# A change to a kernel

A Trainium2 kernel in raw Bass. Each change is traced through the code before it is run; then its result is given, and at the end why.

## The inputs

From the reference program:

~~~python
D_MODEL = 2048
BATCH = 1
SEQ = 256
DEPTH = 1
CHUNK = 64
EPS = 1e-6
S5_GROUPS = 32
S5_GROUP_DIM = 16
S5_WIDTH = S5_GROUPS * S5_GROUP_DIM
S5_STATE = 64
S5_DT_MIN = 1e-3
S5_DT_MAX = 1e-1
HG_HEADS = 6
HG_DK = 128
HG_DV = 128
HG_KEY_WIDTH = HG_HEADS * HG_DK
HG_WIDTH = HG_HEADS * HG_DV
ML_HEADS = 4
ML_DH = 192
ML_WIDTH = ML_HEADS * ML_DH
ML_CONV = 4
MIX_WIDTH = S5_WIDTH + HG_WIDTH + ML_WIDTH
N_BRANCH = 3
FFN_DIM = 5632
FFN_CONV = 3
IN_WIDTHS = (S5_WIDTH,
             HG_KEY_WIDTH, HG_KEY_WIDTH,
             HG_WIDTH, HG_WIDTH,
             ML_WIDTH, ML_WIDTH, ML_WIDTH,
             ML_HEADS, ML_HEADS,
             N_BRANCH * D_MODEL)
IN_TOTAL = 12040
_first_inputs = first_inputs
_narrow_inputs = first_inputs
MLA_HEADS = 8
Q_LORA = 512
KV_LORA = 512
QK_NOPE = 128
QK_ROPE = 64
V_DIM = 128
ROPE_THETA = 10000.0
Q_BLOCK = 128
DIL_HEADS = 8
DIL_DIM = 128
DIL_PATTERNS = ((128, 1), (512, 4), (2048, 16))
DIL_BLOCK = 64
N_BRANCH_2 = 2
def setup_inputs(seed=0):
    out = dict(first_inputs(seed))
    for name, value in second_inputs(seed + 1).items():
        if name != "x":
            out[name + "_2"] = value
    return out
def setup_inputs(seed=0):
    import zlib
    import numpy as np
    out = dict(_drawn_inputs(seed))
    spreads = {}
    factors = {'g_mix_2': 8.0,
     'b_gate_2': 8.0,
     'g_cq_2': 8.0,
     'w_uq_2': 8.0,
     'g_ckv_2': 8.0,
     'w_ukv_2': 6.286,
     'g_q_nope_2': 8.0,
     'g_q_rope_2': 8.0,
     'g_k_nope_2': 8.0,
     'g_k_rope_2': 8.0,
     'g_q_dil_2': 64.0,
     'g_k_dil_2': 64.0,
     'w_o_mla_2': 6.285,
     'g_ffn_2': 29.765}
    for name, (base, spread) in spreads.items():
        noise = np.random.default_rng([zlib.crc32(name.encode()), seed]).standard_normal(out[name].shape)
        drawn = base * np.exp(spread * noise) if base else spread * noise
        out[name] = __import__('jax').numpy.asarray(drawn.astype(out[name].dtype))
    for name, factor in factors.items():
        out[name] = (out[name] * factor).astype(out[name].dtype)
    return out
~~~

## The kernel

This version passes the check below. Parts that the changes do not touch are left out, as marked.

~~~python
from contextlib import ExitStack
import numpy as np
import concourse.bass as bass
from concourse import mybir
F32 = mybir.dt.float32
R32 = mybir.dt.float32r
I32 = mybir.dt.int32
ALU = mybir.AluOpType
ACT = mybir.ActivationFunctionType
AX = mybir.AxisListType
P = 128
T = 256
TB = T // P
D = 2048
KT = D // P
EPS = 1e-6
RING = 4
UNIT = KT * P
AHEAD = 2
# ... lines 20 to 33 left out
SPLIT_UP = 34
# ... lines 35 to 61 left out
GATES, HALF = 48, UNIT // 2
# ... lines 63 to 67 left out
def gate_tile(c):
    for first, last, at in ((0, 20, 62), (20, 38, 28), (38, 46, 82), (46, 48, 90)):
        if first <= c < last:
            return at + c - first
GATE_TILE = {gate_of(c): gate_tile(c) for c in range(GATES)}
# ... lines 73 to 76 left out
        self.sem, self.base, self.i, self.per, self.k = sem, 0, None, 0, 0
    def add(self, n=1):
        self.k += n
    def value(self):
        if self.i is None or self.per == 0:
            return self.base + self.k
        return self.i * self.per + (self.base + self.k)
# ... lines 84 to 91 left out
        self.landed, self.rounded, self.lowered, self.consumed, self.drained = (
            [Count(s) for s in sems] for sems in (landed, rounded, lowered, consumed, drained))
    def next(self, drained=True, split=False):
# ... lines 95 to 97 left out
        before, free = self.consumed[s].value(), self.drained[s].value()
# ... lines 99 to 115 left out
    def skip(self, n, drained=True, split=False):
# ... lines 117 to 131 left out
def build(nc, t, out):
    with ExitStack() as ctx:
        def sb(name, shape, dt=F32):
            return ctx.enter_context(nc.sbuf_tensor(name, shape, dt))
        def alias(name, base, shape, at=0, more=0):
            return nc.alloc_sbuf_tensor_at(name, shape, R32, offset=base + at * T * 4 + more)
        ring = sb("ring", [P, RING, UNIT])
        ring_base = nc.sbuf_base - RING * UNIT * 4
        xT = sb("xT", [P, KT, T])
        hT = sb("hT", [P, KT, T])
        hT_base = nc.sbuf_base - KT * T * 4
        vec = sb("vec", [P, VCOLS])
        cst = sb("cst", [P, 3, P])
        pick = sb("pick", [P, 3, 2 * HEADS - 1])
        w_if = sb("w_if", [P, KT, 32 + ML])
        ones = sb("ones", [P, P])
        acol = sb("acol", [P, TB, ML])
        lb = sb("lb", [P, 4, HG])
        s5c = sb("s5c", [P, 16, S5_STATES])
        s5p = sb("s5p", [P, S5_STEPS, 2, S5_STATES])
        small = sb("small", [P, 2, 8])
        xms = sb("xms", [P, T])
        xrs = sb("xrs", [P, T])
        xtmp = sb("xtmp", [P, T])
        sb("arena_pad", [P, -nc.sbuf_base % 128 // 4])
        ARENA = nc.sbuf_bytes_remaining // 4 // 16 * 16
        arena = sb("arena", [P, ARENA])
        arena_base = nc.sbuf_base - ARENA * 4
        def tiles(at, n):
            assert at + n * T <= ARENA, (at + n * T, ARENA)
            return arena[:, at:at + n * T].rearrange("p (k t) -> p k t", t=T)
        w_low = alias("w_low", ring_base, [P, RING, UNIT])
        w_high = alias("w_high", arena_base, [P, RING, UNIT], 94, W_SHIFT)
        mix_high, mix_low = (alias(f"mix_{n}", arena_base, [P, KT, T], a) for n, a in (("high", 46), ("low", 62)))
        in2_early = alias("in2_early", hT_base, [P, 8, 2, T])
        in2_mid = alias("in2_mid", arena_base, [P, 3, 2, T], 88)
        in2_next = alias("in2_next", arena_base, [P, 1, 2, T], 127)
        in2_late = alias("in2_late", arena_base, [P, KT - LATE, 2, T], 0)
        in2 = [part[:, k] for part, n in ((in2_early, 8), (in2_mid, 3), (in2_next, 1), (in2_late, KT - LATE))
               for k in range(n)]
        in2_high, in2_low = [x[:, 0] for x in in2], [x[:, 1] for x in in2]
        out_both = alias("out_both", arena_base, [P, 2, KT, T], 46)
        out_high, out_low = out_both[:, 0], out_both[:, 1]
# ... lines 175 to 180 stand in the diff
        y2_all, y2_band = alias("y2_all", arena_base, [P, HEADS, T], 0), alias("y2_band", arena_base, [P, HEADS, T], 26)
        y2_low = alias("y2_low", arena_base, [P, 26, T], 0)
        up_early, up_late = alias("up_early", hT_base, [P, 8, 2, T]), alias("up_late", arena_base, [P, 8, 2, T], 78)
        ups = [part[:, k] for part in (up_early, up_late) for k in range(8)]
        acts_both = alias("acts_both", arena_base, [P, 2, FF_TILES, T], 0)
        acts_low, acts_high = acts_both[:, 0], acts_both[:, 1]
        MT = tiles(0, M_TILES)
        VN = arena[:, 34 * T:46 * T].rearrange("p (b h c) -> p b h c", b=TB, c=P)
        W = 94 * T
        CONV, CA, QH, KH = tiles(78 * T, 6), MT[:, CX0:CX0 + 6], tiles(W + 6 * T, 6), tiles(W + 12 * T, 6)
        rows = arena[0:ML, W + 18 * T:W + 24 * T].rearrange("p (k t) -> p k t", t=T)
        MB, TH = tiles(W + 24 * T, 4), tiles(W + 28 * T, 4)
        PM = arena[:, W:W + 6 * T].rearrange("p (h c) -> p h c", h=ML)
        HH, MSQ = CA, QH
        HK, HPR, HX1 = tiles(W, 6), tiles(W + 6 * T, 6), tiles(W + 12 * T, 6)
        HX0, HF, HQ = MT[:, CX0:CX0 + 6], MT[:, F0:F0 + 6], MT[:, Q0:Q0 + 6]
        PD = tiles(W + 18 * T, 6)
        PO = arena[:, W + 24 * T:W + 27 * T].rearrange("p (h c) -> p h c", h=HG)
        hmask = arena[:, W + 33 * T:W + 37 * T].bitcast(I32).rearrange("p (l c) -> p l c", l=8)
        HO, HSQ = HX1, HX0
        SR, SI = tiles(W, 4), tiles(W + 4 * T, 4)
        turns = [(tiles(82 * T, 4), tiles(86 * T, 4))] + [(tiles(W + 16 * T, 4), tiles(W + 20 * T, 4))] * 3
        tmp_r, tmp_i = tiles(W + 24 * T, 4), tiles(W + 28 * T, 4)
        GA = tiles(W + 33 * T, 4)
        s5_b, s5_c = arena[:, 12 * T:16 * T], arena[:, W + 12 * T:W + 16 * T]
        c_re, c_im, c_new, c_tmp = (arena[:, a * T:(a + 2) * T].rearrange("p (n c) -> p n c", c=S5_ROWS)
                                    for a in (106, 108, 102, 104))
        powers = arena[:, 90 * T:94 * T].rearrange("p (j n a) -> p j n a", j=4, a=S5_SIDE)
        ACTS = tiles(0, FF_TILES)
        cv = tiles(127 * T, 4)
        sum2, square2 = arena[:, 129 * T:130 * T], arena[:, 130 * T:131 * T]
        final_rs, mix2_rs = arena[:, 42 * T:43 * T], arena[:, 43 * T:44 * T]
        in2_rs = arena[:, 44 * T:45 * T]
        P2 = tiles(8 * T, 26)
        VD = arena[:, 34 * T:42 * T].rearrange("p (b h c) -> p b h c", b=TB, c=P)
# ... lines 216 to 218 left out
        VM = arena[:, 86 * T:94 * T].rearrange("p (b h c) -> p b h c", b=TB, c=P)
# ... lines 220 to 228 left out
        bank = [ctx.enter_context(nc.psum_tensor(f"bank{i}", [P, 2, T], F32)) for i in range(4)]
# ... lines 230 to 232 left out
        def sem(name):
            return ctx.enter_context(nc.semaphore(name))
# ... lines 235 to 237 left out
        consumed = [sem(f"unit_consumed{s}") for s in range(RING)]
        drained = [sem(f"bank_drained{s}") for s in range(RING)]
        x_landed = [sem(f"x_landed{g}") for g in range(4)]
        gain_landed, vec_landed, cst_landed = sem("mix_norm_landed"), sem("vec_landed"), sem("cst_landed")
        start_rounded, start_lowered = sem("start_rounded"), sem("start_lowered")
        start_squared, start_summed = sem("start_squared"), sem("start_squares_summed")
        factor_turned, mix_done, h_normed = sem("token_factor_turned"), sem("mix_function_done"), sem("h_normalised")
        hmask_landed, band_landed, x_stored = sem("hmask_landed"), sem("band_landed"), sem("x_stored")
        ones_set = sem("ones_set")
        dve_chain, act_chain = sem("dve_chain"), sem("act_chain")
        norm_squared, norm_summed = sem("norm_squared"), sem("norm_summed")
        norm_mean, norm_rooted, norm_done = sem("norm_mean"), sem("norm_rooted"), sem("norm_done")
        norm_rows, norm_spread = sem("norm_rows_ready"), sem("norm_rows_spread")
        conv_ready, conv_act, qk_ready = sem("ml_conv_ready"), sem("ml_conv_act"), sem("ml_qk_ready")
        if_summed, rows_abs, rows_log, rows_ready, rows_thr = (sem("ml_if_summed"), sem("ml_rows_abs"),
                                                               sem("ml_rows_log"), sem("ml_rows_ready"),
                                                               sem("ml_rows_threshold"))
        cast_done, cast_taken = sem("ml_broadcast_done"), sem("ml_broadcast_taken")
        ml_scored, ml_arg, ml_exp, ml_p = sem("ml_scored"), sem("ml_arg"), sem("ml_exp"), sem("ml_p")
        ml_den_taken = sem("ml_den_taken")
        ml_den, ml_rden, ml_num, ml_h = sem("ml_den"), sem("ml_rden"), sem("ml_num"), sem("ml_h")
        ml_done = sem("ml_done")
        hg_x, hg_scored, hg_taken, hg_out, hg_kept = (sem("hg_x"), sem("hg_scored"), sem("hg_taken"),
                                                      sem("hg_out"), sem("hg_kept"))
        hg_done = sem("hg_done")
        lb_arg, lb_exp = sem("hg_bound_arg"), sem("hg_bound_exp")
        s5_arg, s5_fn = sem("s5_arg"), sem("s5_function")
        s5_fed, s5_in, s5_states = sem("s5_fed"), sem("s5_input_turned"), sem("s5_states")
        s5_c_made = sem("s5_output_matrix_made")
        s5_pre, s5_gelu = sem("s5_pre"), sem("s5_gelu")
        s5_gate, s5_done = sem("s5_gate"), sem("s5_done")
        s5_b_landed, s5_c_landed, s5_out = sem("s5_b_landed"), sem("s5_c_landed"), sem("s5_out")
        h_rounded, h_lowered = sem("h_rounded"), sem("h_lowered")
        half_landed = [sem(f"half_landed{s}") for s in range(RING)]
        half_rounded = [sem(f"half_rounded{s}") for s in range(RING)]
        half_lowered = [sem(f"half_lowered{s}") for s in range(RING)]
# ... lines 274 to 279 stand in the diff
        y_rounded, y_lowered = sem("y_rounded"), sem("y_lowered")
        y2_rounded, y2_lowered = sem("y2_rounded"), sem("y2_lowered")
        raw_rounded, raw_lowered = sem("raw_rounded"), sem("raw_lowered")
        raw_squared, raw_summed = sem("raw_squared"), sem("raw_squares_summed")
        acts_rounded, acts_lowered = sem("acts_rounded"), sem("acts_lowered")
        last_acts_lowered = sem("last_acts_lowered")
        down_drained = [sem(f"down_drained{b}") for b in range(2)]
        at_scored, at_max, at_exp, at_p = sem("at_scored"), sem("at_max"), sem("at_exp"), sem("at_p")
        at_turned, at_pt, at_out, at_kept = sem("at_turned"), sem("at_pt"), sem("at_out"), sem("at_kept")
        at_bias = sem("at_bias")
        in2_made, gate2_summed, gate2_done = sem("in2_made"), sem("gate2_summed"), sem("gate2_done")
        key_turned = sem("key_rope_turned")
        block = ctx.enter_context(nc.Block())
# ... lines 293 to 298 stand in the diff
            return pick[:, part, HEADS - 1 - h:2 * HEADS - 1 - h]
        def each_tile(sq, n):
            return [[(picked(k), sq[:, k])] for k in range(n)]
        blk32, ident, causal = cst[:, 0], cst[:, 1], cst[:, 2]
        def spread(h, n):
            return ident[0:n, h:h + 1].broadcast_to([n, P])
        squares = [xrs, xtmp]
        X_NORM = dict(src=xT, ms=xms, rs=xrs, groups=[None], n=D)
        NORMS = [
            X_NORM,
            dict(src=HH, sq=MSQ, rows=ML, n=ML_DH, groups=[
                [(picked(h, 1 + a // 64 if b - a < P else 0), MSQ[:, k]) for k, a, b, _ in PIECES[h]]
                for h in range(ML)]),
            dict(src=HO, sq=HSQ, rows=HG, groups=each_tile(HSQ, HG), n=P),
            X_NORM,
            X_NORM,
            X_NORM,
            dict(src=CQ, sq=SQE[:, 0:4], ms=MSE, rs=RSE, groups=all_tiles(SQE[:, 0:4], 4), n=512),
            dict(src=CKV, sq=SQE[:, 4:8], ms=MSE, rs=RSE, groups=all_tiles(SQE[:, 4:8], 4), n=512),
            dict(src=QD, sq=SQE, rows=HEADS, groups=each_tile(SQE, HEADS), n=P),
            dict(src=KD, sq=SQE, rows=HEADS, groups=each_tile(SQE, HEADS), n=P),
            dict(src=KR, sq=SQE[:, 0:2], ms=MSE, rs=RSE, n=64,
                 groups=[[(blk32, SQE[:, 0]), (blk32, SQE[:, 1])]]),
            dict(src=QR, sq=RS[:, 4:8], ms=MS[:, 0:2], rs=RS[:, 0:2], n=64,
                 groups=[[(blk32, RS[:, 4 + g]), (blk32, RS[:, 6 + g])] for g in range(2)]),
            dict(src=QN, sq=SQ, rows=HEADS, groups=each_tile(SQ, HEADS), n=P),
            dict(src=KN, sq=SQ, rows=HEADS, groups=each_tile(SQ, HEADS), n=P),
            X_NORM,
        ]
        N_CQ, N_CKV, N_QD, N_KD, N_KR, N_QR, N_QN, N_KN = range(6, 14)
        SCORES, TURNED, OUTPUT = [2, 3, 0], 6, 7
        def latent_banks(j):
            return 0 if j % 2 == 0 else 2
        @block.sync
        def _(sp):
# ... lines 334 to 365 left out
            halves = Units(half_landed, half_rounded, half_lowered, half_consumed, drained)
            def load_half(src, cols=HALF, after=None):
                s, _, before, _, _ = halves.next(False)
# ... lines 369 to 374 left out
            def load_gate(c):
                m, n = gate_of(c)
                for half in range(2):
                    load_half(t["w_gates"][KT * m + n][:, half * HALF:(half + 1) * HALF])
            for part in range(2):
                for half in range(2):
                    c = slice(half * 4 * ML_DH, (half + 1) * 4 * ML_DH)
# ... lines 382 to 390 left out
            for c in range(21, GATES - 1):
                load_gate(c)
            free = [c.value() for c in halves.consumed]
            load_gate(GATES - 1)
            free[2:] = [c.value() for c in halves.consumed[2:]]
            for half in range(2):
                load_half(t["w_glu"][0][:, half * HALF:(half + 1) * HALF])
            glu = [c.value() for c in halves.consumed[0:2]]
# ... lines 399 to 436 left out
        def _(pe):
# ... lines 438 to 442 left out
            def mm(o, lhsT, rhs, first=True, last=True):
                return nc.tensor.matmul(o, lhsT, rhs, start=first, stop=last)
# ... lines 445 to 607 left out
            for j in range(1, RING):
                unit_split(project_split(mix_highs, mix_lows, at=RING))
                if j == 2:
                    norm[0] += 1
                    pe.wait_ge(ones_set, 1)
                    pe.wait_ge(start_summed, 1)
                    for k in range(4):
                        last = mm(bank[RING][:, 1], ones[:], hT[:, k], k == 0, k == 3)
                    last.then_inc(norm_summed, 1)
            for j in range(RING):
                unit_split(project_split(mix_highs, mix_lows), bank_used=False)
            unit_split(project_split(mix_highs, mix_lows))
            pe.wait_ge(cst_landed, 48)
            pe.wait_ge(norm_done, 1)
            turn_factor(xrs)
            unit_split(project_split(mix_highs, mix_lows))
            for g in range(3):
                tokens(g % 2 == 1, mix_highs, mix_lows)
            rounds_split(6, project_split(mix_highs, mix_lows))
            pe.wait_ge(h_normed, KT)
            for k in range(KT):
                last = mm(bank[7][0:32 + ML, 0], w_if[:, k], hT[:, k], k == 0, k == KT - 1)
            last.then_inc(if_summed, 1)
            halves = Units(half_landed, half_rounded, half_lowered, half_consumed, drained)
            halves.drained = units.drained
            def take_half():
                s, there, _, _, _ = halves.next(False)
                pe.wait_ge(half_landed[s], there)
                return s
            def gate():
                at = (halves.pos + 1) % RING
                free = halves.drained[at].value()
                if free > 0:
                    pe.wait_ge(drained[at], free)
                for half in range(2):
                    s, _, _, _, _ = halves.next(half == 1, True)
# ... lines 644 to 651 stand in the diff
                        last = mm(bank[at][:, 0], half_low[:, s, c], h_high[:, k], False, k == KT - 1)
                    last.then_inc(half_consumed[s], 1)
            pe.wait_ge(conv_act, 1)
            for part in range(2):
                if part:
                    pe.wait_ge(qk_ready, 1)
                for h in range(ML):
                    if h % 2 == 0:
                        s = take_half()
                    for o, q0, q1, e in PIECES[h]:
                        for n, (k, _, _, _) in enumerate(PIECES[h]):
                            c = (2 * (h % 2) + n) * ML_DH + e
                            last = mm(bank[4 + o // 2][q0:q1, o % 2], half_raw[:, s, c:c + q1 - q0], CA[:, k],
                                      n == 0, n == 1)
                    if h % 2:
                        last.then_inc(half_consumed[s], 1)
            pe.wait_ge(h_lowered, RING)
            gate()
            pe.wait_ge(rows_ready, 1)
            pe.wait_ge(qk_ready, 2)
            for b in range(TB):
                mm(bank[4][:, 0, b * ML:(b + 1) * ML], rows[:, 2, b * P:(b + 1) * P], ident[0:ML, 0:ML])
            for h in range(ML):
                last = mm(bank[5 + h // 2][:, h % 2], spread(h, ML), rows[:, 3])
            last.then_inc(cast_done, 1)
            gate()
            pe.wait_ge(rows_thr, 1)
            pe.wait_ge(cast_taken, 1)
            for h in range(ML):
                last = mm(bank[5 + h // 2][:, h % 2], spread(h, ML), rows[:, 5])
            last.then_inc(cast_done, 1)
            gate()
            pe.wait_ge(cast_taken, 2)
            for h in range(ML):
                for b in range(TB):
                    for n, (k, p0, p1, _) in enumerate(PIECES[h]):
# ... lines 688 to 773 left out
            for c in range(GATES_FED, GATES):
# ... lines 775 to 959 left out
        def _(act):
# ... lines 961 to 985 left out
            def round_weights(cols):
                s, there, _, _, _ = ahead.next(False, split=True)
                act.wait_ge(landed[s], there)
                A(w_high[:, s, 0:cols], ring[:, s, 0:cols], ACT.Copy).then_inc(rounded[s], 1)
# ... lines 990 to 995 left out
            def tokens(dst, g, split, factor=None, first=False):
# ... lines 997 to 1003 left out
                for b in range(TB):
                    A(dst[:, b, 4 * g:4 * g + 4].rearrange("p h c -> p (h c)"), bank_row[banks[b]],
                      ACT.Copy, scale=1.0 if factor is None else factor[:, b, 0:1]).then_inc(drained[banks[b]], 1)
            def round_merged(n, high, whole):
                s, _, _, _, free = units.next()
                act.wait_ge(drained[s], free + 1)
                A(high[:, n], whole[:, n], ACT.Copy).then_inc(merged_rounded, 1)
            def merge(high, whole, split):
                if not split:
                    ahead.skip(units.pos + KT - ahead.pos, False)
                for n in range(KT):
                    if split or n >= KT - AHEAD:
# ... lines 1016 to 1024 left out
            def round_raw(gain):
                norm[0] += 1
                def high(n):
                    s, _, _, _, free = units.next()
                    act.wait_ge(drained[s], free + 1)
                    A(ups[n][:, 0], xT[:, n], ACT.Copy, scale=v(gain, n)).then_inc(raw_rounded, 1)
# ... lines 1031 to 1038 left out
            def round_down_raw():
                def high(n):
                    A(in2_high[n], xT[:, n], ACT.Copy, scale=s5c[:, 0, n:n + 1]).then_inc(raw_rounded, 1)
                act.wait_ge(gains_made, 1)
                for n in range(KT):
                    for q in range(4):
                        s, _, _, there, _ = units.next(False)
                        round_weights(DOWN * P if 4 * n + q + AHEAD < 4 * KT else UNIT)
# ... lines 1047 to 1078 left out
            for g in range(4):
                act.wait_ge(x_landed[g], 16)
                for k in range(4 * g, 4 * g + 4):
                    A(mix_high[:, k], xT[:, k], ACT.Copy, scale=v("mix_norm", k)).then_inc(start_rounded, 1)
# ... lines 1083 to 1092 left out
            for j in range(10):
                while ahead.pos <= j + AHEAD:
# ... lines 1095 to 1101 left out
                    act.wait_ge(s5_arg, 1)
                    A(s5c[:, 7], s5c[:, 1], ACT.Exp)
                    act.wait_ge(lb_arg, 1)
                    A(lb[:, 1], lb[:, 0], ACT.Exp).then_inc(lb_exp, 1)
                if j == 9:
                    A(s5c[:, 8], s5c[:, 4], ACT.Sin)
                    A(s5c[:, 9], s5c[:, 6], ACT.Sin).then_inc(s5_fn, 1)
            act.wait_ge(factor_turned, 1)
            link(A(acol[:], bank[RING + 1][:, 1, 0:TB * ML].rearrange("p (b h) -> p b h", h=ML), ACT.Copy))
            for g in range(3):
                tokens(VN, g, True, acol)
            def apply(n, function):
                s, _, _, _, free = units.next()
                act.wait_ge(drained[s], free + 1)
                A(MT[:, n], MT[:, n], function).then_inc(mix_done, 1)
            def applied(at, n, function):
                with act.Fori(0, n) as i:
                    units.enter(i)
                    ahead.enter(i, drained=0, split=1)
                    for j in range(RING):
                        round_weights(UNIT)
                        apply(bass.ds(i * RING + (at + j), 1), function)
                units.leave(n)
                ahead.leave(n)
            applied(F0, 3, ACT.Sigmoid)
            applied(Q0, 2, ACT.Silu)
            for j in range(RING):
                if j < AHEAD:
                    round_weights(UNIT)
                apply(Q0 + 2 * RING + j, ACT.Silu)
            halves = Units(half_landed, half_rounded, half_lowered, half_consumed, drained)
            halves.drained = units.drained
            halves_ahead = Units(half_landed, half_rounded, half_lowered, half_consumed, drained)
            halves_ahead.skip(4, False)
            def gate(c):
# ... lines 1137 to 1144 stand in the diff
                    act.wait_ge(half_landed[s], there)
                    A(half_high[:, s], half_raw[:, s], ACT.Copy).then_inc(half_rounded[s], 1)
            act.wait_ge(conv_ready, 1)
            A(CA, CONV, ACT.Silu).then_inc(conv_act, 1)
            act.wait_ge(h_normed, KT)
            for q in range(RING):
                A(h_high[:, 4 * q:4 * q + 4], hT[:, 4 * q:4 * q + 4], ACT.Copy).then_inc(h_rounded, 1)
            act.wait_ge(rows_abs, 1)
            link(A(rows[:, 0], rows[:, 0], ACT.Exp, scale=-1.0))
            A(rows[:, 0], rows[:, 0], ACT.Ln, bias=1.0).then_inc(rows_log, 1)
            for n, (dst, scale) in enumerate(((QH, 1.0), (KH, ML_DH ** -0.5))):
                halves.next(False)
                s, _, _, there, _ = halves.next(False)
                act.wait_ge(half_consumed[s], there)
                for j in range(3):
                    last = A(dst[:, 2 * j:2 * j + 2], bank[4 + j][:], ACT.Copy, scale=scale)
                last.then_inc(qk_ready, 1)
                if n:
                    act.wait_ge(rows_ready, 1)
                    A(rows[:, 5], rows[:, 4], ACT.Exp, scale=-1.0).then_inc(rows_thr, 1)
                round_gate()
            gate(0)
            act.wait_ge(cast_done, 1)
            A(acol[:], bank[4][:, 0, 0:TB * ML].rearrange("p (b h) -> p b h", h=ML), ACT.Copy)
            for j in range(2):
                last = A(MB[:, 2 * j:2 * j + 2], bank[5 + j][:], ACT.Copy)
            last.then_inc(cast_taken, 1)
            round_gate()
            gate(1)
            act.wait_ge(cast_done, 2)
            for j in range(2):
                last = A(TH[:, 2 * j:2 * j + 2], bank[5 + j][:], ACT.Copy)
            last.then_inc(cast_taken, 1)
            for h in range(ML):
                act.wait_ge(ml_arg, h + 1)
# ... lines 1180 to 1183 left out
            round_gate()
            act.wait_ge(ml_h, 1)
            square()
            gate(5)
            root()
            for c in (6, 7):
                round_gate()
                gate(c)
            for c in range(8, 16):
                round_gate()
                gate(c)
            act.wait_ge(hg_out, 1)
            for j in range(3):
                last = A(HO[:, 2 * j:2 * j + 2], bank[4 + j][:], ACT.Copy)
            link(last)
            square()
            round_gate()
            gate(16)
            root()
            for c in (17, 18):
                round_gate()
                gate(c)
            for c in range(19, GATES_FED):
                round_gate()
                gate(c)
            act.wait_ge(s5_out, S5_TILES)
            act.wait_ge(norm_done, 3)
            for m, at in enumerate((Q0, O0)):
                A(y_high[:, 6 * m:6 * m + 6], MT[:, at:at + 6], ACT.Copy).then_inc(y_rounded, 1)
            round_gate()
            gate(GATES_FED)
            act.wait_ge(s5_pre, S5_TILES)
            A(GA, GA, ACT.Gelu_apprx_tanh).then_inc(s5_gelu, 1)
            for c in range(GATES_FED + 1, GATES - 1):
                round_gate()
# ... lines 1219 to 1224 stand in the diff
            for f in range(S5_TILES):
                last = A(MT[:, U0 + f], bank[4 + f // 2][:, f % 2], ACT.Sigmoid, bias=v("b_glu", f))
            last.then_inc(s5_gate, 1)
            round_weights(UNIT)
            act.wait_ge(s5_done, 1)
            A(u_high[:], MT[:, U0:U0 + S5_TILES], ACT.Copy).then_inc(y_rounded, 1)
            merge(out_high, out_sum, True)
            round_raw("ffn_norm")
            acts, convs = Count(ff_done), Count(conv_made)
            def round_act(n):
                A(acts_high[:, bass.ds(n, 1)], ACTS[:, bass.ds(n, 1)], ACT.Copy).then_inc(acts_rounded, 1)
            def copy_half():
                p = (units.pos - 1) % RING
                act.wait_ge(drained[p], units.drained[p].value())
                s, _, _, there, _ = units.next()
                act.wait_ge(consumed[s], there)
                A(xms[:], bank[s][:, 1], ACT.Copy).then_inc(half_copied, 1)
            def pair_round(i, cols, late, first=False):
                for j in range(2):
                    round_weights(cols[2 * j])
                    if first and j == 0:
                        root()
                        act.wait_ge(norm_done, norm[0])
                    copy_half()
                    if late[j]:
                        act.wait_ge(ff_done, acts.value())
                        round_act(i * 2 + j - 1)
                    round_weights(cols[2 * j + 1])
                    convs.add()
                    act.wait_ge(conv_made, convs.value())
                    A(cv[:, 2 * j], cv[:, 2 * j], ACT.Silu).then_inc(silu_pair, 1)
                    copy_half()
                    acts.add()
            def pair_rounds(first, n, late):
                with act.Fori(0, n) as i:
# ... lines 1260 to 1268 left out
            def feed_forward():
                half = SPLIT_UP // 2
                pair_round(0, [UNIT] * RING, (False, True), first=True)
                pair_rounds(1, half - 1, (True, True))
                pair_round(half, [UNIT] * RING, (True, False))
                pair_rounds(half + 1, 20 - half, (False, False))
# ... lines 1275 to 1277 left out
                A(acts_high[:, SPLIT_UP:last], ACTS[:, SPLIT_UP:last], ACT.Copy).then_inc(acts_rounded, 1)
                act.wait_ge(ff_done, acts.value())
                A(acts_high[:, last:], ACTS[:, last:], ACT.Copy).then_inc(acts_rounded, 1)
# ... lines 1281 to 1291 left out
            for u in range(IN2 + GATES2):
# ... lines 1293 to 1295 left out
                if u == 14:
                    act.wait_ge(factor_turned, 2)
                    link(A(acol[:], bank[RING + 1][:, 1, 0:TB * ML].rearrange("p (b h) -> p b h", h=ML), ACT.Copy))
# ... lines 1299 to 1306 left out
                A(G2[:, g], G2[:, g], ACT.Sigmoid, bias=v("b_gate", g)).then_inc(gate2_done, 1)
# ... lines 1308 to 1322 left out
            def latent_drain(j, dst):
                s, _, _, there, _ = units.next()
                act.wait_ge(consumed[s], there)
                for half in range(2):
                    last = A(dst[half], bank[latent_banks(j) + half][:], ACT.Copy)
                last.then_inc(drained[s], 1)
            def four(x, j):
                return [x[:, 4 * j + 2 * half:4 * j + 2 * half + 2] for half in range(2)]
# ... lines 1331 to 1352 left out
            def slope(d):
                A(BS[d % 2], band[:, 0:2], ACT.Copy, scale=SLOPES[d]).then_inc(at_bias, 1)
# ... lines 1355 to 1368 left out
            def keep(i):
# ... lines 1370 to 1372 left out
                A(high[:, h % HEADS], bank[OUTPUT][:, 0], ACT.Copy).then_inc(y2_rounded, 1)
                A(whole[:, h % HEADS], bank[OUTPUT][:, 0], ACT.Copy).then_inc(at_kept, 1)
# ... lines 1375 to 1381 left out
            for i in range(2 * HEADS):
# ... lines 1383 to 1389 left out
                A(PS[i % 2], bank[TURNED][:], ACT.Copy).then_inc(at_pt, 1)
# ... lines 1391 to 1400 left out
        def _(dve):
# ... lines 1402 to 1412 left out
            def tt(o, a, b, op=M):
                return V.tensor_tensor(o, a, b, op)
# ... lines 1415 to 1575 left out
            def empty(u):
                s, _, _, there, _ = units.next()
                dve.wait_ge(consumed[s], there)
                n = u if u < 10 else u - 12
                tt(MT[:, n], bank[s + RING if u < RING else s][:, 0], xrs[:]).then_inc(drained[s], 1)
            MIX = 46
            for u in range(MIX):
                while ahead.pos < min(MIX, max(u + AHEAD + 1, u // 2 + 6)):
                    lower_weights(UNIT)
                if u < 10 or u >= 22:
                    empty(u)
                if u == 9:
                    drained_all()
                    units.skip_tokens(3)
                if u == 2:
                    dve.wait_ge(vec_landed, 16)
                    s5_angles()
                if u == 3:
                    s5_angles_shifted()
                if u == 10:
                    hg_bounds()
                if u == 11:
                    s5_first_power()
                if 12 <= u < 20:
                    s5_power(u - 11) if u - 11 < S5_STEPS else s5_input_factors()
                if 20 <= u < 20 + ML_TILES:
                    last = ml_conv(u - 20)
                    if u == 19 + ML_TILES:
                        last.then_inc(conv_ready, 1)
                if 20 + ML_TILES <= u < 28 + ML_TILES:
                    s5_table((u - 20 - ML_TILES) // 4, (u - 20 - ML_TILES) % 4)
                if u >= MIX - KT:
                    k = u - (MIX - KT)
                    stt(hT[:, k], xT[:, k], v("mix_norm", k), xrs[:]).then_inc(h_normed, 1)
            drained_all()
# ... lines 1611 to 1621 stand in the diff
            stt(rows[:, 0], rows[:, 3], -1.0, rows[:, 3], M, MAX).then_inc(rows_abs, 1)
            link(V.tensor_scalar(rows[:, 3], rows[:, 3], 0.0, None, MIN))
            for q in range(RING):
                k = slice(4 * q, 4 * q + 4)
                dve.wait_ge(h_rounded, q + 1)
                tt(h_low[:, k], hT[:, k], h_high[:, k].bitcast(F32), SUB).then_inc(h_lowered, 1)
            dve.wait_ge(rows_log, 1)
            link(tt(rows[:, 3], rows[:, 3], rows[:, 0], SUB))
            link(V.memset(rows[:, 4], 1.0))
            link(V.tensor_tensor_scan(rows[:, 1], rows[:, 4], rows[:, 3], 0.0, M, ADD))
            link(tt(rows[:, 2], rows[:, 2], rows[:, 1], SUB))
            link(V.tensor_tensor_scan(rows[:, 3], rows[:, 2], rows[:, 2], 0.0, MAX, MAX))
            tt(rows[:, 4], rows[:, 1], rows[:, 3], ADD).then_inc(rows_ready, 1)
            lower_gate()
            lower_gate()
            dve.wait_ge(qk_ready, 2)
            dve.wait_ge(cast_taken, 1)
            for h in range(ML):
                V.tensor_scalar(PM[:, h, 0:T], MB[:, h], acol[:, 0, h:h + 1], 0.0, SUB, MAX)
                V.tensor_scalar(PM[:, h, T:], MB[:, h, P:], acol[:, 1, h:h + 1], 0.0, SUB, MAX).then_inc(ml_arg, 1)
            lower_gate()
            def s5_turn(f, part):
                four = slice(4 * f, 4 * f + 4)
                size = [P, 4, S5_SIDE, S5_SIDE]
                lo_c, lo_s = (powers[:, j, four].rearrange("p n (o a) -> p n o a", o=1).broadcast_to(size)
                              for j in (0, 1))
                hi_c, hi_s = (powers[:, j, four].rearrange("p n (a o) -> p n a o", o=1).broadcast_to(size)
                              for j in (2, 3))
                c4, s4, t4 = (x.rearrange("p n (a b) -> p n a b", b=S5_SIDE) for x in (*turns[f], tiles((4 if f else 74) * T, 4)))
                if part == 0:
                    link(tt(c4, hi_c, lo_c))
                    link(tt(t4, hi_s, lo_s))
                    link(tt(c4, c4, t4, SUB))
                else:
                    link(tt(s4, hi_c, lo_s))
# ... lines 1657 to 1690 left out
            def halves(ap, B):
                return ap.rearrange("p k t -> p (k t)").rearrange("p (n two b) -> p n two b", two=2, b=B)
            def meet(lvl):
                B = 1 << (lvl - 1)
# ... lines 1695 to 1697 left out
                x, q, k, pf, pr = (halves(a, B) for a in (X, HQ, HK, HF, HPR))
# ... lines 1699 to 1768 left out
                    s5_turn(f, 0)
                    lower_gate()
                    s5_turn(f, 1)
                    lower_gate()
                    dve.wait_ge(s5_out, f)
                dve.wait_ge(s5_fed, f + 1)
                tt(tmp_r, turn_s, late[:, :, 0])
                tt(SR, turn_c, late[:, :, 0])
                tt(tmp_i, turn_s, late[:, :, 1])
                tt(SI, turn_c, late[:, :, 1]).then_inc(s5_in, 1)
                dve.wait_ge(s5_in, f + 1)
                lower_gate()
                link(tt(SR, SR, tmp_i, ADD))
                link(tt(SI, SI, tmp_r, SUB))
                if f == 0:
                    s5_output_matrix(0)
                else:
                    s5_kept(f - 1)
                lower_gate()
                for n in range(4):
                    m = mag[:, 4 * f + n:4 * f + n + 1].broadcast_to([P, T])
                    V.tensor_tensor_scan(tmp_r[:, n], m, SR[:, n], 0.0, M, ADD)
                    last = V.tensor_tensor_scan(tmp_i[:, n], m, SI[:, n], 0.0, M, ADD)
                    if n == 1:
                        lower_gate()
                link(last)
                lower_gate()
                link(tt(SR, turn_c, tmp_r))
                link(tt(SI, turn_s, tmp_r))
                link(tt(tmp_r, turn_s, tmp_i))
                tt(tmp_i, turn_c, tmp_i).then_inc(s5_states, 1)
                dve.wait_ge(s5_states, f + 1)
                if f == 0:
                    s5_output_matrix(1)
                lower_gate()
            for c in range(GATES_FED, GATES):
# ... lines 1805 to 1810 stand in the diff
                    .then_inc(y_lowered, 1)
            for c in range(GATES):
                units.drained[2 * c % RING + 1].add()
            lower_weights(UNIT)
            dve.wait_ge(s5_gate, 1)
            tt(MT[:, U0:U0 + 4], MT[:, U0:U0 + 4], GA).then_inc(s5_done, 1)
            lower_weights(UNIT)
            dve.wait_ge(y_rounded, 3)
            tt(y_low[:, U0:U0 + S5_TILES], MT[:, U0:U0 + S5_TILES], u_high[:].bitcast(F32), SUB).then_inc(y_lowered, 1)
            merges = [0]
            def merge(pair, third, high, low, split):
                base = merges[0]
                merges[0] += 1
                if not split:
                    ahead.skip(units.pos + KT - ahead.pos, False)
                def lower_merged(n):
                    dve.wait_ge(merged_rounded, KT * base + n + 1)
                    tt(low[:, n], out_sum[:, n], high[:, n].bitcast(F32), SUB).then_inc(merged_lowered, 1)
                for n in range(KT):
                    s, _, _, there, free = units.next()
                    if split or n >= KT - AHEAD:
                        lower_weights(UNIT)
                    if n > 1:
                        lower_merged(n - 2)
                    if n == KT - 1:
                        lower_merged(n - 1)
                    dve.wait_ge(consumed[s], there)
                    two = pair(n)
                    gated = tt(two, two, bank[s][:])
                    if third:
                        gated.then_inc(dve_chain, 1)
                        chain.add()
                        gated = tt(third(n), third(n), bank[RING + s][:, 0])
                    link(gated)
                    last = tt(out_sum[:, n], two[:, 0], two[:, 1], ADD)
# ... lines 1846 to 1893 left out
            def down_raw():
                def low(n):
                    lower_raw(n, in2_high[n], in2_low[n], s5c[:, 0, n:n + 1])
                for n in range(KT):
                    b = n % 2
                    for q in range(4):
                        s, _, _, there, _ = units.next(False)
                        lower_weights(DOWN * P if 4 * n + q + AHEAD < 4 * KT else UNIT)
# ... lines 1902 to 1912 left out
            def down(after):
# ... lines 1914 to 1932 left out
                turn(7, [DOWN * P] * 6 + [after] * AHEAD)
# ... lines 1934 to 1936 left out
            def gate_third(n):
                at = GATE_TILE[2, n]
                return arena[:, at * T:(at + 1) * T]
# ... lines 1940 to 1944 left out
            halves = Count(half_copied)
            def convolved(n, half, o, s):
# ... lines 1947 to 1949 left out
                halves.add()
                dve.wait_ge(half_copied, halves.value())
# ... lines 1952 to 1957 left out
                made_half(last, half)
            def made_half(last, half):
                if half == 0:
# ... lines 1961 to 1965 left out
            def scaled(n, half, o, s):
                halves.add()
                dve.wait_ge(half_copied, halves.value())
                tt(o, bank[s][:, 0], xms[:], ADD).then_inc(drained[s], 1)
                dve.wait_ge(drained[s], units.drained[s].value())
                made_half(tt(o, o, xrs[:]), half)
            def pair_round(i, cols, made, first=False):
                for j in range(2):
                    for half in range(2):
                        s, _, _, there, _ = units.next()
                        lower_weights(cols[2 * j + half])
                        if first and 2 * j + half == 0:
                            raw_root()
                        dve.wait_ge(consumed[s], there)
                        made(i * RING + (2 * j + half), half, cv[:, 2 * j + half], s)
# ... lines 1981 to 1984 left out
            def feed_forward(made, links):
                acts.add(SPLIT_UP)
                pair_round(0, [UNIT] * RING, made, first=True)
                with dve.Fori(0, 20) as i:
# ... lines 1989 to 1992 left out
                    halves.enter(i, RING)
# ... lines 1994 to 1999 left out
                halves.leave(20)
# ... lines 2001 to 2079 left out
            def key_step():
                root = root_step()
                for half in range(2):
                    last = stt(KR[:, half], KR[:, half], v("g_k_rope", half), root[:, 0])
# ... lines 2084 to 2090 left out
            def lower_ahead(u):
                while ahead.pos - base < min(SPLIT2, u + AHEAD + 1):
# ... lines 2093 to 2140 left out
            for half in range(2):
                for g in range(2):
                    k = 2 * half + g
                    last = stt(QR[:, k], QR[:, k], v("g_q_rope", half), root[:, g])
# ... lines 2145 to 2246 left out
def host_layout(g):
    a = {}
    w = g["w_in"][0]
    at = np.cumsum([0, 512, 768, 768, 768, 768, 768, 768, 768, 4, 4])
# ... lines 2251 to 2338 left out
    for lvl in range(1, 8):
        B = 1 << (lvl - 1)
# ... lines 2341 to 2356 left out
~~~

## The check

Each version is built for the chip and then run in the instruction-level simulator with its race detector on. The run must end, and the outputs must be finite and agree with the reference within bounds. A version can fail by a data race, a semaphore race, a deadlock, NaN or inf, wrong values, a read of memory that it has not written, or a refusal by the build. The simulator fills memory that was never written with NaN and refuses most reads of bytes that still belong to an earlier tile. The race detector takes semaphore waits and drains, with what follows from them, as order. Queue order serves between TensorE's matmuls and transposes, except in the row-tile case below; on another engine it does not order a compute instruction's write after an earlier compute instruction's read, whatever the distance. It also counts as data races, when nothing orders them, two engines on one PSUM bank and 32-partition quadrant, reads included; two matmuls from different row tiles of one tiling mode into one bank and quadrant; and two Pool instructions in which different Q7 cores both read or both write the same 16 partitions, the cores being counted from each operand's start partition. A wait on an engine's compute instruction covers its earlier compute instructions. Most reads of SBUF or PSUM bytes last written under another tensor's name are refused, padding included.

## Change 1, to the kernel above

~~~diff
--- before.py
+++ after.py
@@ -175,6 +175,9 @@
         y_high, y_low = alias("y_high", arena_base, [P, 12, T], 4), alias("y_low", arena_base, [P, M_TILES, T], 0)
         u_high = alias("u_high", arena_base, [P, S5_TILES, T], 127)
         h_high, h_low = alias("h_high", arena_base, [P, KT, T], 46), alias("h_low", hT_base, [P, KT, T])
+        h_apart = (arena_base - hT_base) // 4 + 46 * T
+        h_span = alias("h_span", hT_base, [P, 2 * h_apart])
+        h_both = h_span[:].rearrange("p (a d) -> p a d", a=2)[:, ::-1]
         half_raw = ring[:, 0:2].rearrange("p s (q c) -> p (s q) c", c=HALF)
         half_low = alias("half_low", ring_base, [P, RING, HALF])
         half_high = alias("half_high", ring_base, [P, RING, HALF], 2 * UNIT // T)
@@ -274,6 +277,7 @@
         half_consumed = [sem(f"half_consumed{s}") for s in range(RING)]
         silu_pair, ff_done, conv_made = sem("silu_pair"), sem("ff_act_done"), sem("ff_conv_made")
         half_copied = sem("ff_low_half_copied")
+        gate_copied = sem("gate_low_half_copied")
         x_normed, gains_made = sem("x_normalised"), sem("mix2_gains_made")
         raw_squared2, raw_summed2 = sem("raw_squared_with_gain"), sem("raw_squares_with_gain_summed")
         merged_rounded, merged_lowered = sem("merged_rounded"), sem("merged_lowered")
@@ -293,6 +297,9 @@
         def v(name, n=0, rows_=P):
             c = VAT[name] + n
             return vec[0:rows_, c:c + 1]
+        def gate_at(c):
+            at = gate_tile(c)
+            return arena[:, at * T:(at + 1) * T]
         def all_tiles(sq, n):
             return [[(ones[:], sq[:, k]) for k in range(n)]]
         def picked(h, part=0):
@@ -644,8 +651,7 @@
                     pe.wait_ge(half_rounded[s], halves.rounded[s].value())
                     for j in range(KT // 2):
                         k, c = KT // 2 * half + j, slice(j * P, (j + 1) * P)
-                        mm(bank[at][:, 0], half_high[:, s, c], h_high[:, k], k == 0, False)
-                        mm(bank[at][:, 0], half_high[:, s, c], h_low[:, k], False, False)
+                        mm(bank[at][:], half_high[:, s, c], h_both[:, :, k * T:(k + 1) * T], k == 0, False)
                     pe.wait_ge(half_lowered[s], halves.lowered[s].value())
                     for j in range(KT // 2):
                         k, c = KT // 2 * half + j, slice(j * P, (j + 1) * P)
@@ -1137,8 +1143,15 @@
                 halves.next(False, True)
                 s, _, _, there, _ = halves.next(True, True)
                 act.wait_ge(half_consumed[s], there)
-                at = gate_tile(c)
-                A(arena[:, at * T:(at + 1) * T], bank[s][:, 0], ACT.Sigmoid).then_inc(drained[s], 1)
+                A(gate_at(c), bank[s][:, 1], ACT.Copy).then_inc(gate_copied, 1)
+                if c:
+                    gate_sigmoid(c - 1)
+                waiting[c] = (s, halves.drained[s].value())
+            waiting = {}
+            def gate_sigmoid(c):
+                s, there = waiting[c]
+                act.wait_ge(drained[s], there)
+                A(gate_at(c), gate_at(c), ACT.Sigmoid)
             def round_gate():
                 for half in range(2):
                     s, there, _, _, _ = halves_ahead.next(False, split=True)
@@ -1219,6 +1232,7 @@
                 gate(c)
             round_weights(UNIT)
             gate(GATES - 1)
+            gate_sigmoid(GATES - 1)
             halves.next(False)
             s, _, _, there, _ = halves.next(False)
             act.wait_ge(half_consumed[s], there)
@@ -1611,11 +1625,19 @@
             dve.wait_ge(mix_done, 24)
             half_units = Units(half_landed, half_rounded, half_lowered, half_consumed, drained)
             half_units.skip(4, False)
+            gates = [0]
+            def sum_gate(c):
+                at = (2 * c + 1) % RING
+                dve.wait_ge(gate_copied, c + 1)
+                tt(gate_at(c), bank[at][:, 0], gate_at(c), ADD).then_inc(drained[at], 1)
             def lower_gate():
                 for half in range(2):
                     s, _, _, _, _ = half_units.next(False, split=True)
+                    if half and gates[0] >= AHEAD:
+                        sum_gate(gates[0] - AHEAD)
                     dve.wait_ge(half_rounded[s], half_units.rounded[s].value())
                     tt(half_low[:, s], half_raw[:, s], half_high[:, s].bitcast(F32), SUB).then_inc(half_lowered[s], 1)
+                gates[0] += 1
             dve.wait_ge(if_summed, 1)
             link(V.tensor_scalar(rows[:, 2], bank[7][0:ML, 0], v("b_ig", 0, ML), None, ADD))
             link(V.tensor_scalar(rows[:, 3], bank[7][32:32 + ML, 0], v("b_fg", 0, ML), None, ADD))
@@ -1805,6 +1827,8 @@
                 lower_gate()
                 if c == GATES_FED + 1:
                     s5_kept(S5_TILES - 1)
+            for c in range(GATES - AHEAD, GATES):
+                sum_gate(c)
             for m, at in enumerate((Q0, O0)):
                 dve.wait_ge(y_rounded, m + 1)
                 tt(y_low[:, at:at + 6], MT[:, at:at + 6], y_high[:, 6 * m:6 * m + 6].bitcast(F32), SUB)\
~~~

### Trace

1. Hunks in the diff's order.
- Aliases: `h_span` at `hT_base`, of `2 * h_apart` float32r per partition, and `h_both`, its two rows in reverse order.
- Semaphore `gate_copied`.
- Helper `gate_at(c)`, the arena tile of gate c.
- TensorE `gate()`: two matmuls of T columns become one of 2T columns into `bank[at][:]`, reading `h_both`.
- ScalarE `gate(c)`: Copy of `bank[s][:, 1]`, increment of `gate_copied`, then the Sigmoid of gate c-1 after a wait on `drained[s]`.
- ScalarE tail: `gate_sigmoid(GATES - 1)`.
- VectorE: `sum_gate` inside `lower_gate`, counter `gates`.
- VectorE tail: `sum_gate` for 46 and 47.

2. Address of the pair. `h_apart = (arena_base - hT_base) // 4 + 46 * T` elements. Row a=0 starts at `hT_base`, which is `h_low`. Row a=1 starts at `hT_base + 4 * h_apart = arena_base + 46*T*4`, which is `h_high`. The reversal puts high first. So column half 0 receives weight-high times h-high, and half 1 receives weight-high times h-low. For k=0 the columns are 0:256, for k=8 2048:2304, for k=15 3840:4096, each the right tile in both rows. The values are the intended ones.

3. Operand legality. The stationary operand is 128 columns. The moving operand is [128, 2, 256], 512 elements, within the limit. The output is 512 fp32, 2 KiB, one bank. The partition dim steps one row of `h_span`. Does the negative step fit 16 bits? hT is 4096 words, 46*T is 11776, and the small tensors between add a few thousand, giving about 19 thousand. It is far below the 32768 that the Trainium skill's SBUF page names as too large. The span of twice that, about 150 KiB, starts 48 KiB past the start of `ring` and ends near 198 KiB past it; `ARENA` must hold at least 131 tiles (`cv` reaches 127+4), so the span ends inside the arena. The exact `VCOLS` is left out, but the margin is several KiB.

4. Who writes these bytes, under which name? ScalarE: `A(h_high[:, 4 * q:4 * q + 4], hT[...], ACT.Copy)`, through tensor `h_high`. VectorE: `tt(h_low[:, k], hT[:, k], h_high[:, k].bitcast(F32), SUB)`, through tensor `h_low`. The hunk leaves both as separate `alias(...)` calls, each its own `alloc_sbuf_tensor_at` with its own name. The new matmul reads `h_both`, a view of tensor `h_span`. Nothing printed writes through `h_span`. At the first trip, half 0, j=0, the read covers h_high tile 0 (last written as `h_high`) and h_low tile 0 (last written as `h_low`). The check says that most reads of bytes last written under another tensor's name are refused.

5. Is there an escape, for instance the printed code already reading across names? `out_high, out_low` are slices of `out_both`; `acts_low, acts_high` of `acts_both`; `in2_high`, `in2_low` come from the same parts; `ups` likewise; `half_raw` is a view of `ring`, not an alias. `h_high[:, k].bitcast(F32)` keeps the handle. The pairs that are read jointly all have one name. The new read has no such arrangement, so the suspicion stands.

6. PSUM accumulation. At half 0, k=0, `start` is set on the 512-column matmul, clearing the bank's written-bits and overwriting all columns. The later 15 add to both halves. The half_low matmuls write `[:, 0]` with start False, where the bits are set. Half 1 starts at k=8, with start False. Each half receives its sum.

7. Banks and counts. TensorE has `at = (halves.pos + 1) % RING`; after four `take_half` the positions are 4, 6, 8, so at is 1, 3, 1. VectorE has `(2 * c + 1) % RING`: 1, 3, 1. ScalarE's `s` is the second half's slot: 1, 3. All agree. Each gate gives one increment of `drained[at]`, formerly by ScalarE, now by VectorE. VectorE's add waits `gate_copied >= c + 1`, which follows ScalarE's read, so the two engines are not on the bank together. TensorE's wait for gate c on `drained[at]` covers both readers of gate c-2. Its matmuls are in turn complete before ScalarE reads through `half_consumed[s]`.

8. Operands of `sum_gate`: one PSUM input, one SBUF input, SBUF output; legal for VectorE. In place the add waits on the Copy. The Sigmoid waits on the add through `drained[s]`, the value being recorded after `next(True, True)`. The helper `next` is partly left out.

9. Deadlock question. lower_gate 0 and 1 sum nothing. lower_gate 2 lowers half 0, then sums gate 0, which needs ScalarE's `gate(0)` and TensorE's gate 0, whose halves were lowered before. ScalarE's `gate(1)` waits for sum 0, inside lower_gate 2; gate 2 was rounded by the `round_gate()` before `gate(1)`. VectorE's intervening waits, `qk_ready` 2 and `cast_taken` 1, are issued earlier on ScalarE. In the middle, `gate(16)` waits for sum 15, in lower_gate 17, while `root()` follows `gate(16)` on ScalarE. Whether VectorE waits for that root before lower_gate 17 lies in left-out lines; the same holds for `gate(5)`. At the end, `gate(46)` waits for sum 45 in lower_gate 47, rounded just before; sums 46 and 47 follow, and `gate_sigmoid(47)` is met before `y_rounded` 3 is needed. No printed cycle.

10. Gate results read later. `merge` on VectorE runs after `dve.wait_ge(s5_gate, 1)`, a ScalarE increment issued after `gate_sigmoid(GATES - 1)`, so every Sigmoid is covered. Tiles 62 to 91 and 28 to 45 do not meet `h_high` at 46 to 61.

11. Is the read of `h_both` ordered? `pe.wait_ge(h_lowered, RING)` precedes the first gate and covers all of `h_low`; VectorE's `h_rounded` waits cover `h_high`. Order is present; only ownership of the bytes fails.

12. Weighing. Arithmetic, banks and counts close. The left-out norm steps leave a small chance of a deadlock, but gate 0 on TensorE comes before them. The first fault met on every schedule is the first matmul with `h_both[:, :, 0:T]`, which reads through `h_span` bytes last written as `h_high` and `h_low`. The forecast is a refused read of another tensor's data.

Verdict before the run: it reads memory that it has not written, or goes out of bounds (chance of passing: 29 in 100).

### Result

The version read memory that it had not written, or went out of bounds.

~~~text
RuntimeError: Attempt to read data for sbuf tensor h_span_63 (id: 38) accessed memory that's potentially conflicting with
  - h_high_61 (line 137, 
~~~

## Trying a fix

Step 4 found it. The message's reader `h_span_63` (id 38) is the tensor behind `h_both`; `h_high_61`, created through the helper at line 137, owns the bytes. The rest of the list is cut. Both writers must go through `h_span` too.

~~~diff
--- before.py
+++ after.py
@@ -175,7 +175,7 @@
         y_high, y_low = alias("y_high", arena_base, [P, 12, T], 4), alias("y_low", arena_base, [P, M_TILES, T], 0)
         u_high = alias("u_high", arena_base, [P, S5_TILES, T], 127)
-        h_high, h_low = alias("h_high", arena_base, [P, KT, T], 46), alias("h_low", hT_base, [P, KT, T])
         h_apart = (arena_base - hT_base) // 4 + 46 * T
         h_span = alias("h_span", hT_base, [P, 2 * h_apart])
+        h_high, h_low = [h_span[:, a:a + KT * T].rearrange("p (k t) -> p k t", t=T) for a in (h_apart, 0)]
         h_both = h_span[:].rearrange("p (a d) -> p a d", a=2)[:, ::-1]
         half_raw = ring[:, 0:2].rearrange("p s (q c) -> p (s q) c", c=HALF)
~~~

The Copy, the subtraction and both matmuls now name one tensor, and the two views start at the same addresses as before, so the ownership refusal should go. Counts and space stay unchanged. The main risk is a deadlock that the first fault hid: `gate(5)` or `gate(16)` stands before `root()` and now waits for a sum in a later `lower_gate`. A lesser risk is that the check treats the gap between the rows as read. Chance of passing: 64 in 100.

The patched version passed the check.

The pass confirms that naming was the refusal, and that neither a deadlock around `root()` nor the gap between the rows stops this build; the patched version was not run on a chip. The patch only quiets the check: addresses, instructions and order are those of the failing version. It gives up nothing of the merged matmul. `out_both` and `acts_both` already follow this form, and no other printed place needs it.

## Why change 1 failed

The rule is the check's own: most reads of bytes last written under another tensor's name are refused, this matmul's among them, whatever the addresses and waits. Before the change each gate matmul read `h_high[:, k]` or `h_low[:, k]` by itself, under the name that its writer had used, so no read crossed names.

Going by the printed code a chip would not be harmed (not run): the bytes were written, and `pe.wait_ge(h_lowered, RING)` covers both writers.

The trace in hindsight. The forecast was right, and step 4 decided it; step 5 looked for an exception and step 11 separated order from ownership. The recount agrees: gate banks 1, 3, 1 from positions 4, 6, 8; sum c inside lower_gate c+2, so sum 15 in 17 and sum 45 in 47; gate tiles 62 to 91 and 28 to 45 clear of 46 to 61. The figures "about 19 thousand" and "near 198 KiB" in step 3 rest partly on sizes not printed, and steps 8 and 9 on left-out lines. The pass of the patched version, which leaves the handshake of ScalarE and VectorE as the change wrote it, settles in the simulator the doubt about a deadlock around `root()` and the fit of the span.

To carry over. When a change reads bytes through another alias, such as a new tensor that spans two existing ones, check that the last write of each byte before the read went through that tensor's name; correct addresses and complete waits do not satisfy this checker.
